# Tidying in the mixer builder: the step schedule for early weight splits, the semaphore declarations, a leftover constant, and the entry waits of the S5 rotation tables

A Trainium2 kernel in raw Bass, reviewed for correctness before it was run.

## The reference

~~~python
import math
import jax, jax.numpy as jnp
from jax import lax
import numpy as np
D_MODEL = 1024
BATCH = 1
SEQ = 1024
DEPTH = 1
EPS = 1e-6
MEM_LEN = 256
RET_HEADS = 4
RET_DK = 128
RET_DV = 128
RET_QK_WIDTH = RET_HEADS * RET_DK
RET_V_WIDTH = RET_HEADS * RET_DV
RET_CHUNK = 128
ROPE_BASE = 10000.0
S5_GROUPS = 16
S5_GROUP_DIM = 16
S5_STATE = 64
S5_WIDTH = S5_GROUPS * S5_GROUP_DIM
S5_DT_MIN = 0.001
S5_DT_MAX = 0.1
MEM_HEADS = 4
MEM_HEAD_DIM = 64
MEM_WIDTH = MEM_HEADS * MEM_HEAD_DIM
N_BRANCHES = 3
IN_SPLITS = (RET_QK_WIDTH, RET_QK_WIDTH, RET_V_WIDTH, RET_V_WIDTH, S5_WIDTH, MEM_WIDTH, N_BRANCHES * D_MODEL)
IN_COLS = sum(IN_SPLITS)
PEER_HEADS = 8
PEER_NKEYS = 128
PEER_EXPERTS = PEER_NKEYS * PEER_NKEYS
PEER_QDIM = 256
PEER_HALF = PEER_QDIM // 2
PEER_TOPK = 16
PEER_BLOCK = 128
kernel_name = "hybrid_retention_s5_memattn_peer_block"
def _rms_norm(x, gain):
    xf = x.astype(jnp.float32)
    y = xf * lax.rsqrt(jnp.mean(xf * xf, axis=-1, keepdims=True) + EPS)
    return (y * gain.astype(jnp.float32)).astype(x.dtype)
def _rope(x, positions):
    half = x.shape[-1] // 2
    inv_freq = ROPE_BASE ** (-jnp.arange(half, dtype=jnp.float32) / half)
    ang = positions.astype(jnp.float32)[..., None] * inv_freq
    cos = jnp.cos(ang)[:, :, None, :]
    sin = jnp.sin(ang)[:, :, None, :]
    xf = x.astype(jnp.float32)
    x1, x2 = xf[..., :half], xf[..., half:]
    return jnp.concatenate([x1 * cos - x2 * sin, x1 * sin + x2 * cos], axis=-1)
def _retention(q, k, v):
    bsz, seq, nh, dk = q.shape
    dv = v.shape[-1]
    c = RET_CHUNK
    nc = seq // c
    log_gamma = jnp.log1p(-jnp.exp2(-5.0 - jnp.arange(nh, dtype=jnp.float32)))
    pos = jnp.arange(c, dtype=jnp.float32)
    rel = pos[:, None] - pos[None, :]
    decay_intra = jnp.exp(jnp.where((rel >= 0)[None], rel[None] * log_gamma[:, None, None], -jnp.inf))
    q = q.reshape(bsz, nc, c, nh, dk)
    k = k.reshape(bsz, nc, c, nh, dk)
    v = v.reshape(bsz, nc, c, nh, dv)
    scores = jnp.einsum("bnihd,bnjhd->bnhij", q, k) * decay_intra
    inner = jnp.einsum("bnhij,bnjhe->bnihe", scores, v)
    k_dec = k * jnp.exp((c - 1.0 - pos)[:, None] * log_gamma[None, :])[:, :, None]
    kv = jnp.einsum("bnjhd,bnjhe->nbhde", k_dec, v)
    chunk_decay = jnp.exp(c * log_gamma)[None, :, None, None]
    def step(state, kv_n):
        return state * chunk_decay + kv_n, state
    _, prev = lax.scan(step, jnp.zeros((bsz, nh, dk, dv), jnp.float32), kv)
    q_dec = q * jnp.exp((pos + 1.0)[:, None] * log_gamma[None, :])[:, :, None]
    cross = jnp.einsum("bnihd,nbhde->bnihe", q_dec, prev)
    return (inner + cross).reshape(bsz, seq, nh, dv)
def _complex_linear_op(e1, e2):
    ar1, ai1, br1, bi1 = e1
    ar2, ai2, br2, bi2 = e2
    return (ar2 * ar1 - ai2 * ai1,
            ar2 * ai1 + ai2 * ar1,
            ar2 * br1 - ai2 * bi1 + br2,
            ar2 * bi1 + ai2 * br1 + bi2)
def _s5(u, a_re, a_im, log_dt, b_re, b_im, c_re, c_im, d, w_glu):
    bsz, seq, _ = u.shape
    f32 = jnp.float32
    uf = u.astype(f32).reshape(bsz, seq, S5_GROUPS, S5_GROUP_DIM)
    a_re = a_re.astype(f32)
    a_im = a_im.astype(f32)
    dt = jnp.exp(log_dt.astype(f32))[:, None]
    mag = jnp.exp(a_re * dt)
    lam_re = mag * jnp.cos(a_im * dt)
    lam_im = mag * jnp.sin(a_im * dt)
    den = a_re * a_re + a_im * a_im
    nr = lam_re - 1.0
    ni = lam_im
    cr = ((nr * a_re + ni * a_im) / den)[..., None]
    ci = ((ni * a_re - nr * a_im) / den)[..., None]
    b_re = b_re.astype(f32)
    b_im = b_im.astype(f32)
    bb_re = cr * b_re - ci * b_im
    bb_im = cr * b_im + ci * b_re
    bu_re = jnp.einsum("bsgh,gph->bsgp", uf, bb_re)
    bu_im = jnp.einsum("bsgh,gph->bsgp", uf, bb_im)
    la_re = jnp.broadcast_to(lam_re, bu_re.shape)
    la_im = jnp.broadcast_to(lam_im, bu_im.shape)
    _, _, x_re, x_im = lax.associative_scan(_complex_linear_op, (la_re, la_im, bu_re, bu_im), axis=1)
    y = (jnp.einsum("bsgp,ghp->bsgh", x_re, c_re.astype(f32))
         - jnp.einsum("bsgp,ghp->bsgh", x_im, c_im.astype(f32)))
    y = y.reshape(bsz, seq, S5_WIDTH) + d.astype(f32) * u.astype(f32)
    y = jax.nn.gelu(y)
    lin, gate = jnp.split(y @ w_glu.astype(f32), 2, axis=-1)
    return lin * jax.nn.sigmoid(gate)
def _memory_attention(q, k, v):
    bsz, seq = q.shape[0], q.shape[1]
    scores = jnp.einsum("bshd,bmhd->bhsm", q.astype(jnp.float32), k.astype(jnp.float32)) * (MEM_HEAD_DIM ** -0.5)
    p = jax.nn.softmax(scores, axis=-1)
    out = jnp.einsum("bhsm,bmhd->bshd", p, v.astype(jnp.float32))
    return out.reshape(bsz, seq, MEM_WIDTH)
def _peer(xn, w_q, keys, u_exp, v_exp):
    bsz, seq, dm = xn.shape
    t = bsz * seq
    xt = xn.reshape(t, dm)
    q = (xt @ w_q).reshape(t, PEER_HEADS, 2, PEER_HALF)
    s = jnp.einsum("thcd,hcnd->thcn", q, keys).astype(jnp.float32)
    s_top, i_top = lax.top_k(s, PEER_TOPK)
    cand_s = (s_top[:, :, 0, :, None] + s_top[:, :, 1, None, :]).reshape(t, PEER_HEADS, PEER_TOPK * PEER_TOPK)
    cand_i = (i_top[:, :, 0, :, None] * PEER_NKEYS + i_top[:, :, 1, None, :]).reshape(t, PEER_HEADS, PEER_TOPK * PEER_TOPK)
    s_fin, sel = lax.top_k(cand_s, PEER_TOPK)
    idx = jnp.take_along_axis(cand_i, sel, axis=-1)
    w = jax.nn.softmax(s_fin, axis=-1)
    nb = t // PEER_BLOCK
    def expert_block(args):
        xb, ib, wb = args
        ug = jnp.take(u_exp, ib, axis=0)
        vg = jnp.take(v_exp, ib, axis=0)
        hid = jnp.einsum("td,thkd->thk", xb, ug).astype(jnp.float32)
        act = jax.nn.gelu(hid) * wb
        return jnp.einsum("thk,thkd->td", act, vg.astype(jnp.float32))
    out = lax.map(expert_block, (xt.reshape(nb, PEER_BLOCK, dm),
                                 idx.reshape(nb, PEER_BLOCK, PEER_HEADS, PEER_TOPK),
                                 w.reshape(nb, PEER_BLOCK, PEER_HEADS, PEER_TOPK)))
    return out.reshape(bsz, seq, dm)
def setup_inputs(seed: int = 0) -> dict:
    key = jax.random.key(seed)
    ks = jax.random.split(key, 32)
    f32 = jnp.float32
    def nrm(k, shape, scale):
        return jax.random.normal(k, shape, f32) * scale
    def gain(k, shape):
        return 1.0 + 0.01 * jax.random.normal(k, shape, f32)
    x = nrm(ks[0], (BATCH, SEQ, D_MODEL), 1.0)
    mem = nrm(ks[1], (BATCH, MEM_LEN, D_MODEL), 1.0)
    positions = jnp.arange(SEQ, dtype=jnp.int32)[None, :] + jax.random.randint(ks[2], (BATCH, 1), 0, SEQ, dtype=jnp.int32)
    norm_mix = gain(ks[3], (DEPTH, D_MODEL))
    w_in = nrm(ks[4], (DEPTH, D_MODEL, IN_COLS), D_MODEL ** -0.5)
    norm_mem = gain(ks[5], (DEPTH, D_MODEL))
    w_mem_kv = nrm(ks[6], (DEPTH, D_MODEL, 2 * MEM_WIDTH), D_MODEL ** -0.5)
    s5_a_re = -0.5 + 0.01 * jax.random.normal(ks[7], (DEPTH, S5_GROUPS, S5_STATE), f32)
    s5_a_im = math.pi * jnp.arange(S5_STATE, dtype=f32) + 0.01 * jax.random.normal(ks[8], (DEPTH, S5_GROUPS, S5_STATE), f32)
    s5_log_dt = jax.random.uniform(ks[9], (DEPTH, S5_GROUPS), f32, minval=math.log(S5_DT_MIN), maxval=math.log(S5_DT_MAX))
    s5_b_re = nrm(ks[10], (DEPTH, S5_GROUPS, S5_STATE, S5_GROUP_DIM), (2 * S5_GROUP_DIM) ** -0.5)
    s5_b_im = nrm(ks[11], (DEPTH, S5_GROUPS, S5_STATE, S5_GROUP_DIM), (2 * S5_GROUP_DIM) ** -0.5)
    s5_c_re = nrm(ks[12], (DEPTH, S5_GROUPS, S5_GROUP_DIM, S5_STATE), S5_STATE ** -0.5)
    s5_c_im = nrm(ks[13], (DEPTH, S5_GROUPS, S5_GROUP_DIM, S5_STATE), S5_STATE ** -0.5)
    s5_d = nrm(ks[14], (DEPTH, S5_WIDTH), 1.0)
    s5_w_glu = nrm(ks[15], (DEPTH, S5_WIDTH, 2 * S5_WIDTH), S5_WIDTH ** -0.5)
    w_branch_ret = nrm(ks[16], (DEPTH, RET_V_WIDTH, D_MODEL), RET_V_WIDTH ** -0.5)
    w_branch_s5 = nrm(ks[17], (DEPTH, S5_WIDTH, D_MODEL), S5_WIDTH ** -0.5)
    w_branch_mem = nrm(ks[18], (DEPTH, MEM_WIDTH, D_MODEL), MEM_WIDTH ** -0.5)
    w_out = nrm(ks[19], (DEPTH, D_MODEL, D_MODEL), D_MODEL ** -0.5)
    norm_ffn = gain(ks[20], (DEPTH, D_MODEL))
    peer_w_q = nrm(ks[21], (DEPTH, D_MODEL, PEER_HEADS * PEER_QDIM), D_MODEL ** -0.5)
    peer_keys = nrm(ks[22], (DEPTH, PEER_HEADS, 2, PEER_NKEYS, PEER_HALF), PEER_HALF ** -0.5)
    peer_u = nrm(ks[23], (DEPTH, PEER_EXPERTS, D_MODEL), D_MODEL ** -0.5)
    peer_v = nrm(ks[24], (DEPTH, PEER_EXPERTS, D_MODEL), PEER_HEADS ** -0.5)
    norm_final = gain(ks[25], (D_MODEL,))
    return {"x": x, "mem": mem, "positions": positions, "norm_mix": norm_mix, "w_in": w_in,
            "norm_mem": norm_mem, "w_mem_kv": w_mem_kv, "s5_a_re": s5_a_re, "s5_a_im": s5_a_im,
            "s5_log_dt": s5_log_dt, "s5_b_re": s5_b_re, "s5_b_im": s5_b_im, "s5_c_re": s5_c_re,
            "s5_c_im": s5_c_im, "s5_d": s5_d, "s5_w_glu": s5_w_glu, "w_branch_ret": w_branch_ret,
            "w_branch_s5": w_branch_s5, "w_branch_mem": w_branch_mem, "w_out": w_out,
            "norm_ffn": norm_ffn, "peer_w_q": peer_w_q, "peer_keys": peer_keys, "peer_u": peer_u,
            "peer_v": peer_v, "norm_final": norm_final}
def reference(x, mem, positions, norm_mix, w_in, norm_mem, w_mem_kv, s5_a_re, s5_a_im,
              s5_log_dt, s5_b_re, s5_b_im, s5_c_re, s5_c_im, s5_d, s5_w_glu, w_branch_ret,
              w_branch_s5, w_branch_mem, w_out, norm_ffn, peer_w_q, peer_keys, peer_u,
              peer_v, norm_final):
    bsz, seq, _ = x.shape
    offsets = [int(o) for o in np.cumsum(IN_SPLITS)[:-1]]
    h = x
    for l in range(DEPTH):
        n = _rms_norm(h, norm_mix[l])
        z = n @ w_in[l]
        q_r, k_r, v_r, g_r, u_s5, q_m, gates = jnp.split(z, offsets, axis=-1)
        q_r = _rope(q_r.reshape(bsz, seq, RET_HEADS, RET_DK), positions)
        k_r = _rope(k_r.reshape(bsz, seq, RET_HEADS, RET_DK), positions) * (RET_DK ** -0.5)
        v_r = v_r.reshape(bsz, seq, RET_HEADS, RET_DV).astype(jnp.float32)
        ret = _retention(q_r, k_r, v_r)
        ret = ret * lax.rsqrt(jnp.mean(ret * ret, axis=-1, keepdims=True) + EPS)
        ret = ret.reshape(bsz, seq, RET_V_WIDTH) * jax.nn.silu(g_r.astype(jnp.float32))
        ssm = _s5(u_s5, s5_a_re[l], s5_a_im[l], s5_log_dt[l], s5_b_re[l], s5_b_im[l],
                  s5_c_re[l], s5_c_im[l], s5_d[l], s5_w_glu[l])
        mem_n = _rms_norm(mem, norm_mem[l])
        k_m, v_m = jnp.split(mem_n @ w_mem_kv[l], 2, axis=-1)
        mattn = _memory_attention(q_m.reshape(bsz, seq, MEM_HEADS, MEM_HEAD_DIM),
                                  k_m.reshape(bsz, MEM_LEN, MEM_HEADS, MEM_HEAD_DIM),
                                  v_m.reshape(bsz, MEM_LEN, MEM_HEADS, MEM_HEAD_DIM))
        gate_r, gate_s, gate_m = jnp.split(jax.nn.sigmoid(gates.astype(jnp.float32)), N_BRANCHES, axis=-1)
        merged = (gate_r * (ret @ w_branch_ret[l])
                  + gate_s * (ssm @ w_branch_s5[l])
                  + gate_m * (mattn @ w_branch_mem[l]))
        h = h + (merged @ w_out[l]).astype(h.dtype)
        h = h + _peer(_rms_norm(h, norm_ffn[l]), peer_w_q[l], peer_keys[l], peer_u[l], peer_v[l]).astype(h.dtype)
    return _rms_norm(h, norm_final)
_drawn_inputs = setup_inputs
def setup_inputs(seed=0):
    import zlib
    import numpy as np
    out = dict(_drawn_inputs(seed))
    spreads = {}
    factors = {'norm_mix': 3.79,
     'norm_mem': 8.0,
     's5_a_re': 200.0,
     'norm_ffn': 25.651,
     'norm_final': 175.963,
     's5_a_im': 46.952,
     's5_log_dt': 48.456,
     's5_b_re': 62.024,
     's5_b_im': 60.752,
     's5_c_re': 62.536,
     's5_c_im': 61.664}
    for name, (base, spread) in spreads.items():
        noise = np.random.default_rng([zlib.crc32(name.encode()), seed]).standard_normal(out[name].shape)
        drawn = base * np.exp(spread * noise) if base else spread * noise
        out[name] = __import__('jax').numpy.asarray(drawn.astype(out[name].dtype))
    for name, factor in factors.items():
        out[name] = (out[name] * factor).astype(out[name].dtype)
    return out
~~~

## The kernel before

This version passed the check below.

Parts that the change does not touch are left out, as marked.

~~~python
import math
from contextlib import ExitStack
import numpy as np
import concourse.bass as bass
from concourse import mybir
F32 = mybir.dt.float32
BF16 = mybir.dt.bfloat16
I32 = mybir.dt.int32
U32 = mybir.dt.uint32
ALU = mybir.AluOpType
ACT = mybir.ActivationFunctionType
AX = mybir.AxisListType
P = 128
SEQ, D = 1024, 1024
TB = SEQ // P
KD = D // P
MEM = 256
EPS = 1e-6
HALF = 512
RH, RD = 4, 128
S5T = 8
MH, MD = 4, 64
Q0, K0, V0, G0, U0, GATE0 = 0, 512, 1024, 1536, 2048, 2560
MAGIC = 12582912.0
TWO_PI_HI, TWO_PI_MID, TWO_PI_LO = 6.28125, 0.0019350051879882812, 3.0199159819e-07
PI_BELOW = 3.1415925
GAMMA = [1.0 - 2.0 ** (-5.0 - h) for h in range(RH)]
def constants():
# ... lines 29 to 36 left out
    rows = [np.eye(P), decay.reshape(P, RH * P), kfac, qfac, np.tile(inv, (P, 1)),
            np.tile(np.arange(P, dtype=np.float64), (P, 1)),
            np.tile(np.arange(50, dtype=np.float64), (P, 1))]
    return np.ascontiguousarray(np.concatenate(rows, 1).astype(np.float32))
C_ID, C_DEC, C_KF, C_QF, C_INV, C_IOTA, C_IOTA50 = 0, 128, 640, 644, 648, 712, 840
C_COLS = 890
QUARTERS = 4
def mixer_steps():
    main = [("z", ct, hf) for hf in range(2) for ct in range(4)]
    for hp in range(2):
        for tb in range(TB):
# ... lines 48 to 56 left out
        for tb in range(TB):
            at = 2 * (first + hp * 16 + 2 * tb)
            put(at + 4, ("turn", hp, tb))
            put(at + 6, ("score", hp, tb))
            put(at + 7, ("mix", hp, tb))
            put(at + 10, ("flip", hp, tb))
    chain = [(tb, mp) for tb in range(TB) for mp in range(2)]
    for c, (tb, mp) in enumerate(chain):
        for k, name in enumerate(("ascore", "aturn", "amix", "aflip")):
            put(2 * first + 7 + 4 * c + k, (name, tb, mp))
    for s in range(S5T):
        at = 2 * first + 6 * s
        if s:
            put(at - 2, ("tables", s, 0))
            put(at - 1, ("tables", s, 1))
            put(at, ("tables", s, 2))
        for hf in range(2):
            put(at + 2 * hf, ("bu", s, hf))
            put(at + 2 * hf + 1, ("scan", s, hf))
            put(at + 2 * hf + 2, ("states", s, hf))
            put(at + 3 * hf + 6, ("y", s, hf))
    glu = 2 * first + 6 * S5T + 8
    put(glu, ("glu", 0))
    put(glu + 2, ("glu", 1))
    last = {}
    steps = []
    plan = split_plan()
    def splits(n):
        return [("split", n, i) for i in range(4)]
    steps += [("xturn", tb, kh) for tb in range(4) for kh in range(2)] + [("param", 0)]
    for m, unit in enumerate(main):
        small = extra.pop(2 * m, []) + extra.pop(2 * m + 1, [])
        if m < first:
            steps.append(unit)
            assert not small
        else:
            n = len(small)
            pieces = plan.get(m, [])
            pieces = [None] * (QUARTERS - len(pieces)) + pieces
            for q in range(QUARTERS):
                steps.append(("open", unit, q) if q < QUARTERS - 1 else unit)
                steps += small[n * q // QUARTERS:n * (q + 1) // QUARTERS]
                steps += [pieces[q]] if pieces[q] else []
        steps += [("xturn", tb, kh) for tb in {1: (4,), 2: (5, 6), 3: (7,)}.get(m, ()) for kh in range(2)]
        if m in (1, 2):
            steps += splits(1)[2 * m - 2:2 * m]
        if m == 3:
            steps += [("param", 1)]
        if m in (4, 7):
            steps += splits(2)[:2] if m == 4 else splits(2)[2:]
        if m == 6:
            steps += [("mturn", mt, kh) for mt in range(2) for kh in range(2)]
        if m == 7:
            steps += [("bturn", s) for s in range(0, S5T, 2)] + [("tables", 0, part) for part in range(3)]
        if m == 10:
            steps += [("mk", 0), ("mk", 1), ("mv", 0), ("mv", 1)]
        if unit[0] == "gate" and unit[2] == 2 and unit[3] >= 2:
            steps.append(("gturn", unit[1], unit[3] - 2))
            if unit[3] == TB - 1:
                if unit[1] == 1:
                    steps += [("gturn", 1, TB - 2), ("gturn", 1, TB - 1)]
        if unit[0] == "gate" and unit[1] == 1 and unit[2] == 0 and unit[3] < 2:
            steps.append(("gturn", 0, TB - 2 + unit[3]))
    assert not extra, extra
    steps += [("out", dh, tb) for dh in range(2) for tb in range(TB)]
    return steps
LOADS = [("z", None, ("z", 3, 1)), ("qk", 0, ("qk", 0, TB - 1)), ("vg", 0, ("vg", 0, TB - 1)),
         ("mem", None, ("mv", 1)), ("qk", 1, ("qk", 1, TB - 1)), ("vg", 1, ("vg", 1, TB - 1))]
LOADS += [("gate", (dh, br), ("gate", dh, br, TB - 1)) for dh in range(2) for br in range(3)]
LOADS += [("out", dh, ("out", dh, TB - 1)) for dh in range(2)]
LOAD_NO = {(k, a): n for n, (k, a, _) in enumerate(LOADS)}
BUFFER = [2, 0, 1, 2, 2, 0, 1, 2, 0, 1, 2, 0, 1, 2]
def split_plan():
    plan = {}
    for m, n in ((13, 4), (25, 6), (39, 7), (43, 8), (48, 9), (56, 10), (64, 11), (72, 12), (80, 13)):
        for i in range(4):
            plan.setdefault(m + i, []).append(("split", n, i))
    plan[22] = [("split", 5, 0)]
    plan[23] = [("split", 5, i) for i in (1, 2, 3)]
    for m, row in ((37, 4), (38, 5), (39, 6), (40, 7), (44, 0), (45, 1), (46, 2), (47, 3)):
        plan.setdefault(m, []).append(("split", "br", row))
    return plan
MAIN = ("z", "qk", "vg", "gate")
OWN_BANK = ("bu", "y", "split", "param", "open", "tables", "scan", "states")
def build_mixer(nc, ins, h_sb, root_h, gain_h, mem_map):
    steps = mixer_steps()
    main_no = {s: n for n, s in enumerate([s for s in steps if s[0] in MAIN])}
    misc_no = {s: n for n, s in enumerate([s for s in steps if s[0] not in MAIN + OWN_BANK])}
    gate_no = {s: n for n, s in enumerate([s for s in steps if s[0] == "gate"])}
    bu_no = {s: n for n, s in enumerate([s for s in steps if s[0] == "bu"])}
    chain_no = {(tb, mp): 2 * tb + mp for tb in range(TB) for mp in range(2)}
    turn_no = {(hp, tb): hp * TB + tb for hp in range(2) for tb in range(TB)}
    ctx = ExitStack()
    ctx.enter_context(nc.allow_non_contiguous_dma("small parameter columns"))
    at = {k: v for k, v in mem_map.items()}
    def sb(region, name, shape, dt=F32):
        size = int(np.prod(shape[1:])) * (2 if dt == BF16 else 4)
        off = at[region]
        at[region] = off + (size + 31) // 32 * 32
        assert at[region] <= mem_map[region] + mem_map[region + "_size"], (region, name, at[region] - mem_map[region])
        return nc.alloc_sbuf_tensor_at(name, shape, dt, offset=off)
    def sem(name):
        return ctx.enter_context(nc.semaphore(name))
# ... lines 160 to 198 left out
    rope = sb("tmp", "rope", [P, 2, TB, 64])
    bsrc = sb("tmp", "bsrc", [P, 2, S5T, P])
    btmp = sb("tmp", "btmp", [P, 2, S5T, P])
    again("tmp", 5120)
    qk = sb("tmp", "qk", [P, 2, HALF])
    vg = sb("tmp", "vg", [P, 2, HALF])
    qkr = sb("tmp", "qkr", [P, HALF])
    kdec = sb("tmp", "kdec", [P, 2, 256])
    sT = sb("tmp", "sT", [P, 256])
    ret = sb("tmp", "ret", [P, 256])
    state = sb("tmp", "state", [P, RH, P])
    pT = sb("tmp", "pT", [P, HALF])
    mo = sb("tmp", "mo", [P, P])
    junk = sb("tmp", "junk", [P, P])
    again("tmp")
    merT_lo = sb("tmp", "merT_lo", [P, 4, TB, 2, P], BF16)
    gp = sb("tmp", "gp", [P, 2, HALF])
    xr = sb("tmp", "xr", [P, 2, HALF])
    sg = sb("sg", "sg", [P, 2, HALF])
    rt = sb("sg", "rt", [P, 2, 256])
    main_ps = [ctx.enter_context(nc.psum_tensor(f"main{i}", [P, HALF], F32)) for i in range(2)]
    misc_ps = [ctx.enter_context(nc.psum_tensor(f"misc{i}", [P, HALF], F32)) for i in range(2)]
    bu_ps = [ctx.enter_context(nc.psum_tensor(f"bu{i}", [P, HALF], F32)) for i in range(2)]
    p_ps = bu_ps
    y_ps = [ctx.enter_context(nc.psum_tensor(f"y{i}", [P, HALF], F32)) for i in range(2)]
    x_in = [sem(f"x_in{i}") for i in range(TB)]
    con_in = sem("con_in")
    par_in = sem("par_in")
    gain_in = sem("gain_in")
    hgain_in = sem("hgain_in")
    b_in = sem("b_in")
    c_in = sem("c_in")
    mem_in = sem("mem_in")
    wfull_in = sem("wfull_in")
    staged = [sem(f"staged{i}") for i in range(2)]
    split_hi, split_done = sem("split_hi"), sem("split_done")
    nh_done, nl_done = sem("nh_done"), sem("nl_done")
    xr_in = [sem(f"xr_in{i}") for i in range(2)]
    hsq_done, hrs_done = sem("hsq_done"), sem("hrs_done")
    sq_done = sem("sq_done")
    rs_done = sem("rs_done")
    n_ready = sem("n_ready")
    main_full, main_out = sem("main_full"), sem("main_out")
    misc_full, misc_out = sem("misc_full"), sem("misc_out")
    p_full, p_out = sem("p_full"), sem("p_out")
    bu_full, bu_out = sem("bu_full"), sem("bu_out")
    y_full = sem("y_full")
    scan_done = sem("scan_done")
    rows_used, half_used = sem("rows_used"), sem("half_used")
    xst_ready, xsi_ready = sem("xst_ready"), sem("xsi_ready")
    half_ready = sem("half_ready")
    bb_ready = sem("bb_ready")
    cneg_ready = sem("cneg_ready")
    ydu_ready = sem("ydu_ready")
    gelu_ready = sem("gelu_ready")
    exp_ready = sem("exp_ready")
    gsig_ready = sem("gsig_ready")
    lam_ready = sem("lam_ready")
    ang_ready = sem("ang_ready")
    rope_ready = sem("rope_ready")
    rot_done = sem("rot_done")
    kdec_done = sem("kdec_done")
    vgate_done = sem("vgate_done")
    ret_done = sem("ret_done")
    retraw_done = sem("retraw_done")
    sg_ready = sem("sg_ready")
    glu_tanh = sem("glu_tanh")
    merged_done = sem("merged_done")
    dchain, pchain, achain = sem("dve_step"), sem("pool_step"), sem("act_step")
    split_no = {s: n for n, s in enumerate([s for s in steps if s[0] == "split"])}
    def weights(eng, kind, arg):
        n = LOAD_NO[(kind, arg)]
        eng.wait_ge(split_done, split_no[("split", n, 3)] + 1)
        return wring[BUFFER[n]]
    def branch_weights(eng, row):
        eng.wait_ge(split_done, split_no[("split", "br", row)] + 1)
    STAGED, per = {}, [0, 0]
    for s in [s for s in steps if s[0] == "split"]:
        per[split_no[s] % 2] += 2 if s[1] != "br" and LOADS[s[1]][0] in ("qk", "vg") else 1
        STAGED[s] = 16 * per[split_no[s] % 2]
    def split_target(s):
        _, n, i = s
        if n == "br":
            return wbr[:, i, 0, :], wbr[:, i, 1, :]
        w = wring[BUFFER[n]][:, 2 * i:2 * i + 2, :, :]
        return w[:, :, 0, :], w[:, :, 1, :]
    def split_source(s):
        t = stage[:, split_no[s] % 2, :]
        return t if s[1] == "br" else t.rearrange("p (k n) -> p k n", k=2)
    def target_free(eng, s):
        _, n, i = s
        if n == "br":
            for last in (("glu", 1),) if i >= 4 else (("aflip", TB - 1, 1), ("flip", 1, TB - 1)):
                eng.wait_ge(misc_out, misc_no[last] + 1)
            return
        before = [m for m in range(n) if BUFFER[m] == BUFFER[n]]
        if before:
            done_by_pe(eng, LOADS[before[-1]][2])
        if n in (1, 2):
            done_by_pe(eng, ("xturn", TB // 2 * n - 1, 1))
    def done_by_pe(eng, step):
        if step[0] in MAIN:
            eng.wait_ge(main_full, main_no[step] + 1)
        else:
            eng.wait_ge(misc_full, misc_no[step] + 1)
    SC = {"ct": 0, "ln": 1}
    (S_ARE, S_AIM, S_LDT, S_DT, S_MAG, S_TH, S_COS, S_SIN, S_LRE, S_LIM, S_DEN, S_CR, S_CI,
     S_T0, S_T1, S_T2, S_T3, S_D, S_POS, S_CN, S_SN, S_POSI) = range(22)
    block = ctx.enter_context(nc.Block())
    @block.sync
    def _(sp):
        w_in = ins["w_in"].rearrange("(k p) n -> p k n", p=P)
        w_out = ins["w_out"].rearrange("(k p) n -> p k n", p=P)
        for tb in range(TB):
            if tb == TB // 2:
                sp.dma_start(wfull[:, :, :], w_in[:, :, U0:U0 + HALF]).then_inc(wfull_in, 16)
            sp.dma_start(xs[:, tb, :], ins["x"][tb * P:(tb + 1) * P, :]).then_inc(x_in[tb], 16)
            if tb == 0:
                sp.dma_start(con[:, :], ins["consts"]).then_inc(con_in, 16)
            if tb == 1:
                for k, name in ((S_ARE, "s5_a_re"), (S_AIM, "s5_a_im"), (S_LDT, "s5_log_dt"), (S_D, "s5_d")):
                    sp.dma_start(small[:, k, 0:ins[name].shape[1]], ins[name]).then_inc(par_in, 16)
                sp.dma_start(small[:, S_POSI, :].bitcast(I32), ins["positions"]).then_inc(par_in, 16)
        sp.dma_start(gain_h[:, :], ins["norm_ffn"]).then_inc(hgain_in, 16)
        sp.dma_start(mem_x[:, :, :], ins["mem"].rearrange("(b p) n -> p b n", p=P)).then_inc(mem_in, 16)
        for k, name in enumerate(("s5_b_re", "s5_b_im")):
            sp.dma_start(bsrc[:, k, :, :], ins[name]).then_inc(b_in, 16)
        for k, name in enumerate(("s5_c_re", "s5_c_im")):
            sp.dma_start(cT[:, k, :, :], ins[name]).then_inc(c_in, 16)
        sp.dma_start(wglu[:, :, :], ins["s5_w_glu"].rearrange("(k p) n -> p k n", p=P)).then_inc(c_in, 16)
        branch_name = {0: ("w_branch_ret", 0), 4: ("w_branch_s5", 4), 6: ("w_branch_mem", 6)}
        for s in [s for s in steps if s[0] == "split"]:
            k = split_no[s]
            if k >= 2:
                sp.wait_ge(split_done, k - 1)
            dst, ready = stage[:, k % 2, :], staged[k % 2]
            _, n, i = s
            if n == "br":
                name, first = branch_name[0 if i < 4 else 4 if i < 6 else 6]
                sp.dma_start(dst, ins[name][(i - first) * P:(i - first + 1) * P, :]).then_inc(ready, 16)
                continue
            kind, arg, _ = LOADS[n]
            dst = dst.rearrange("p (k n) -> p k n", k=2)
            if kind in ("qk", "vg"):
                for j, base in enumerate((Q0, K0) if kind == "qk" else (V0, G0)):
                    sp.dma_start(dst[:, :, 256 * j:256 * j + 256],
                                 w_in[:, 2 * i:2 * i + 2, base + 256 * arg:base + 256 * arg + 256]).then_inc(ready, 16)
            elif kind == "gate":
                col = GATE0 + (1, 2, 0)[arg[1]] * D + arg[0] * HALF
                sp.dma_start(dst, w_in[:, 2 * i:2 * i + 2, col:col + HALF]).then_inc(ready, 16)
            else:
                sp.dma_start(dst, w_out[:, 2 * i:2 * i + 2, arg * HALF:(arg + 1) * HALF]).then_inc(ready, 16)
            if s == ("split", 2, 3):
                done_by_pe(sp, ("z", 3, 1))
# ... lines 353 to 361 left out
    def _(pool):
# ... lines 363 to 409 left out
        def normed(hp, tb):
# ... lines 411 to 418 left out
            pool.tensor_tensor(ret[:, :], ret[:, :], g, ALU.mult).then_inc(ret_done, 1)
        def imaginary(st, hf):
            n = bu_no[("bu", st, hf)]
            pool.wait_ge(scan_done, n + 1)
            pool.tensor_tensor(prod[:, 2, :], ysc[:, hf, 0, :], tab[:, 1, :], ALU.mult).then_inc(half_used, 1)
            link(pool.tensor_tensor(prod[:, 3, :], ysc[:, hf, 1, :], tab[:, 0, :], ALU.mult))
            pool.wait_ge(half_used, n + 1)
            pool.wait_ge(rows_used, n + 1)
            pool.tensor_tensor(ysc[:, hf, 1, :], prod[:, 2, :], prod[:, 3, :], ALU.add).then_inc(xsi_ready, 1)
        for s in steps:
# ... lines 429 to 434 left out
            if s[0] == "mix":
                normed(s[1], s[2])
            if s[0] == "gate" and s[2] > 0:
                _, dh, br, tb = s
                n = gate_no[s]
                pool.wait_ge(p_out, n + 1)
                pool.tensor_tensor(merged[:, tb, :], merged[:, tb, :], gp[:, n % 2, :], ALU.add).then_inc(merged_done, 1)
            if s[0] == "out" and s[1] == 1:
                tb = s[2]
                pool.wait_ge(hsq_done, tb + 1)
# ... lines 445 to 447 left out
    def _(act):
# ... lines 449 to 480 left out
        for s in steps:
# ... lines 482 to 499 left out
            if s[0] == "z":
                _, ct, hf = s
                act.wait_ge(sq_done, TB)
                act.activation(zT[:, ct, hf * HALF:(hf + 1) * HALF], src, ACT.Copy).then_inc(main_out, 1)
            elif s[0] == "qk":
                n = turn_no[(s[1], s[2])]
# ... lines 506 to 518 left out
            elif s[0] == "gate":
                n = gate_no[s]
                if n >= 2:
                    act.wait_ge(p_out, n - 1)
                else:
                    act.wait_ge(vgate_done, 2 * TB)
                act.activation(sg[:, n % 2, :], src, ACT.Tanh, scale=0.5).then_inc(main_out, 1)
# ... lines 526 to 548 left out
            elif s[0] == "ascore":
                act.wait_ge(misc_out, misc_no[s] + 1)
                act.activation(psc[:, :], psc[:, :], ACT.Exp, scale=MD ** -0.5).then_inc(exp_ready, 1)
            elif s[0] == "y" and s[1] % 4 == 3:
                ct, hf = s[1] // 4, s[2]
                act.wait_ge(ydu_ready, 2 * ct + hf + 1)
                u = zT[:, ct, hf * HALF:(hf + 1) * HALF]
                act.activation(u, u, ACT.Gelu_apprx_tanh).then_inc(gelu_ready, 1)
            elif s[0] == "out" and s[1] == 1:
                tb = s[2]
                act.wait_ge(misc_out, misc_no[s] + 1)
# ... lines 560 to 569 left out
    def _(pe):
# ... lines 571 to 585 left out
        def projection(unit, q):
            kind, arg, tb = unit[0], unit[1:-1], unit[-1]
            if q == 0:
                pe.wait_ge(nl_done, 2 * TB)
                main_free(unit)
                weights(pe, kind, arg[0] if kind != "gate" else arg)
            w = wring[BUFFER[LOAD_NO[(kind, arg[0] if kind != "gate" else arg)]]]
            ps = main_ps[main_no[unit] % 2]
            for kd in range(q * KD // QUARTERS, (q + 1) * KD // QUARTERS):
# ... lines 595 to 597 left out
        for s in steps:
# ... lines 599 to 619 left out
            elif k == "z":
                _, ct, hf = s
                w = wfull
                pe.wait_ge(wfull_in, 16)
                ps = main_free(s)
                pe.wait_ge(misc_out, misc_no[("xturn", 4 * hf + 3, 1)] + 1)
                for kd in range(KD):
                    mm = pe.matmul(ps[:, :], w[:, kd, ct * P:(ct + 1) * P], nT[:, kd, hf * HALF:(hf + 1) * HALF],
                                   start=kd == 0, stop=kd == KD - 1)
                mm.then_inc(main_full, 1)
# ... lines 630 to 720 left out
            elif k == "bu":
                _, st, hf = s
                n = bu_no[s]
                if n:
# ... lines 725 to 727 left out
                for c in range(2):
                    mm = pe.matmul(bu_ps[c][:, :], bbT[:, c, st, :], zT[:, st // 4, hf * HALF:(hf + 1) * HALF],
                                   start=True, stop=True)
                mm.then_inc(bu_full, 1)
            elif k == "y":
                _, st, hf = s
                pe.wait_ge(xst_ready, 2 * st + hf + 1)
                pe.wait_ge(xsi_ready, 2 * st + hf + 1)
                pe.wait_ge(cneg_ready, 1)
                if st == 4:
                    pe.wait_ge(ydu_ready, hf + 1)
                for c in range(2):
                    mm = pe.matmul(y_ps[hf][:, :], cT[:, c, st, :], ysc[:, hf, c, :],
                                   start=st % 4 == 0 and c == 0, stop=st % 4 == 3 and c == 1)
                mm.then_inc(y_full, 1)
            elif k == "glu":
# ... lines 744 to 753 left out
            elif k == "gate":
# ... lines 755 to 759 left out
                src, first, rows = ((zhl[:, 0:2], 4, 2), (zhl[:, 2:4], 6, 2), (retT, 0, 4))[br]
                if tb == 0 and dh == 0:
                    last = (("glu", 1), ("aflip", TB - 1, 1), ("flip", 1, TB - 1))[br]
                    pe.wait_ge(misc_out, misc_no[last] + 1)
# ... lines 764 to 776 left out
            elif k == "out":
# ... lines 778 to 781 left out
                for kd in range(KD):
                    src = merT_lo if kd < 4 else merT_hi
                    mm = three(ps[:, :], lambda i: src[:, kd % 4, tb, i, :], lambda i: w[:, kd, i, :],
                               kd == 0, kd == KD - 1)
                mm.then_inc(misc_full, 1)
    @block.vector
    def _(dve):
# ... lines 789 to 828 left out
            link(tt(sm(S_T0), sm(S_LRE), sm(S_ARE), ALU.mult))
            link(tt(sm(S_T3), sm(S_LIM), sm(S_AIM), ALU.mult))
            link(tt(sm(S_T0), sm(S_T0), sm(S_T3), ALU.add))
            link(tt(sm(S_CR), sm(S_T0), sm(S_DEN), ALU.mult))
            link(tt(sm(S_T0), sm(S_LIM), sm(S_ARE), ALU.mult))
            link(tt(sm(S_T3), sm(S_LRE), sm(S_AIM), ALU.mult))
            link(tt(sm(S_T0), sm(S_T0), sm(S_T3), ALU.subtract))
            link(tt(sm(S_CI), sm(S_T0), sm(S_DEN), ALU.mult))
        def input_matrices():
            dve.wait_ge(sq_done, TB + 2)
            dve.wait_ge(b_in, 32)
            cr = sm(S_CR).unsqueeze(2).to_broadcast([P, S5T, P])
            ci = sm(S_CI).unsqueeze(2).to_broadcast([P, S5T, P])
            re, im, t0, t1 = bsrc[:, 0, :, :], bsrc[:, 1, :, :], btmp[:, 0, :, :], btmp[:, 1, :, :]
            tt(t0, im, ci, ALU.mult)
            link(tt(t1, re, ci, ALU.mult))
            tt(re, re, cr, ALU.mult)
            link(tt(im, im, cr, ALU.mult))
            tt(re, re, t0, ALU.subtract)
            tt(im, im, t1, ALU.add).then_inc(bb_ready, 1)
            dve.wait_ge(c_in, 48)
            ts(cT[:, 1, :, :], cT[:, 1, :, :], -1.0, None, ALU.mult).then_inc(cneg_ready, 1)
            dve.tensor_copy(levels[:, 0, 0, :], sm(S_COS))
            link(dve.tensor_copy(levels[:, 1, 0, :], sm(S_SIN)))
            for k in range(8):
                cn, sn, c2, s2 = levels[:, 0, k, :], levels[:, 1, k, :], levels[:, 0, k + 1, :], levels[:, 1, k + 1, :]
                tt(sm(S_T0), sn, sn, ALU.mult)
                tt(sm(S_T1), cn, sn, ALU.mult)
                link(tt(c2, cn, cn, ALU.mult))
                tt(c2, c2, sm(S_T0), ALU.subtract)
                link(ts(s2, sm(S_T1), 2.0, None, ALU.mult))
            dve.memset(btab[:, 0, :, 0:1], 1.0)
            link(dve.memset(btab[:, 1, :, 0:1], 0.0))
            for k in range(4):
                n = 1 << k
                cn = levels[:, 0, k, :].unsqueeze(2).to_broadcast([P, S5T, n])
                sn = levels[:, 1, k, :].unsqueeze(2).to_broadcast([P, S5T, n])
                c, s_, t0, t1 = btab[:, 0, :, 0:n], btab[:, 1, :, 0:n], btmp[:, 0, :, 0:n], btmp[:, 1, :, 0:n]
                tt(t0, s_, sn, ALU.mult)
                tt(t1, c, sn, ALU.mult)
                tt(btab[:, 0, :, n:2 * n], c, cn, ALU.mult)
                link(tt(btab[:, 1, :, n:2 * n], s_, cn, ALU.mult))
                tt(btab[:, 0, :, n:2 * n], btab[:, 0, :, n:2 * n], t0, ALU.subtract)
                link(tt(btab[:, 1, :, n:2 * n], btab[:, 1, :, n:2 * n], t1, ALU.add))
            for m in range(2):
                dve.wait_ge(rs_done, TB + m + 1)
                ts(mem_x[:, m, :], mem_x[:, m, :], stat[:, 24 + m:25 + m], None, ALU.mult).then_inc(n_ready, 1)
        def tables(st, part):
            if part:
                pass
            elif st:
                dve.wait_ge(xst_ready, 2 * st)
                dve.wait_ge(xsi_ready, 2 * st)
            else:
                done_by_pe(dve, ("z", 3, 1))
                dve.wait_ge(nl_done, 2 * TB)
            c, s_ = tab[:, 0, :], tab[:, 1, :]
            if part == 0:
                link(dve.tensor_copy(tab[:, :, 0:16], btab[:, :, st, :]))
            for k in ((4, 5, 6), (7,), (8,))[part]:
                n = 1 << k
                cn, sn = levels[:, 0, k, st:st + 1], levels[:, 1, k, st:st + 1]
                tmp_c, tmp_s = prod[:, 0, 0:n], prod[:, 1, 0:n]
                ts(tmp_c, s_[:, 0:n], sn, None, ALU.mult)
                link(ts(tmp_s, c[:, 0:n], sn, None, ALU.mult))
                stt(c[:, n:2 * n], c[:, 0:n], cn, tmp_c, ALU.mult, ALU.subtract)
                link(stt(s_[:, n:2 * n], s_[:, 0:n], cn, tmp_s, ALU.mult, ALU.add))
        def pair_out(hi, lo, src, factor=None):
            if factor is None:
                link(dve.tensor_copy(hi, src))
                return tt(lo, src, hi, ALU.subtract)
            link(ts(hi, src, factor, None, ALU.mult))
            return stt(lo, src, factor, hi, ALU.mult, ALU.subtract)
        def copy_out(s, dst, cols=HALF):
            n = misc_no[s]
            dve.wait_ge(misc_full, n + 1)
            dve.tensor_copy(dst, misc_ps[n % 2][:, 0:cols]).then_inc(misc_out, 1)
        dve.wait_ge(gain_in, 16 * 2)
        norm(0)
        for s in steps:
            k = s[0]
            if k in ("xturn", "mturn"):
                n = misc_no[s]
                _, b, kh = s
                if k == "xturn" and kh == 0 and b == TB // 2:
                    norm(b)
                if k == "xturn" and kh == 0 and b + 1 < TB and b + 1 != TB // 2:
                    norm(b + 1)
                dve.wait_ge(misc_full, n + 1)
                dst = (nT if k == "xturn" else memT)[:, 4 * kh:4 * kh + 4, b * P:(b + 1) * P]
                g = gains[:, 0 if k == "xturn" else 1, 4 * kh:4 * kh + 4].unsqueeze(2).to_broadcast([P, 4, P])
                tt(dst, misc_ps[n % 2][:, :].rearrange("p (k t) -> p k t", k=4), g, ALU.mult).then_inc(misc_out, 1)
            elif k == "param":
                (parameters, input_matrices)[s[1]]()
            elif k == "split":
                n = split_no[s]
                dve.wait_ge(split_hi, n + 1)
                hi, lo = split_target(s)
                tt(lo, split_source(s), hi, ALU.subtract).then_inc(split_done, 1)
            elif k == "bturn":
                n = misc_no[s]
                dve.wait_ge(misc_full, n + 1)
# ... lines 931 to 956 left out
            elif k == "mix":
# ... lines 958 to 962 left out
                for h in range(2):
                    kv, st = ps[:, 256 + h * P:256 + (h + 1) * P], state[:, 2 * hp + h, :]
                    if tb == 0:
                        i = dve.tensor_copy(st, kv)
                    else:
                        i = stt(st, st, GAMMA[2 * hp + h] ** P, kv, ALU.mult, ALU.add)
                i.then_inc(misc_out, 1)
            elif k == "flip":
# ... lines 971 to 1002 left out
            elif k == "bu":
                _, st, hf = s
                n = bu_no[s]
                c, sn_t = tab[:, 0, :], tab[:, 1, :]
# ... lines 1007 to 1015 left out
            elif k == "scan":
                _, st, hf = s
                dve.wait_ge(bu_out, bu_no[("bu", st, hf)] + 1)
                tt(prod[:, 0, :], prod[:, 0, :], prod[:, 1, :], ALU.add)
                link(tt(prod[:, 2, :], prod[:, 2, :], prod[:, 3, :], ALU.subtract))
                if st:
                    dve.wait_ge(y_full, 2 * (st - 1) + hf + 1)
                mag = small[:, S_MAG, st:st + 1].to_broadcast([P, HALF])
                if hf == 1:
                    dve.wait_ge(xsi_ready, 2 * st + 1)
                    cn, sn = levels[:, 0, 0, st:st + 1], levels[:, 1, 0, st:st + 1]
                    xr_, xi_ = ysc[:, 0, 0, HALF - 1:HALF], ysc[:, 0, 1, HALF - 1:HALF]
                    tt(small[:, S_T0, 0:1], xi_, sn, ALU.mult)
# ... lines 1029 to 1031 left out
                for c2 in range(2):
                    init = 0.0 if hf == 0 else small[:, S_CN + c2, 1:2]
                    i = dve.tensor_tensor_scan(ysc[:, hf, c2, :], mag, prod[:, 2 * c2, :], init, ALU.mult, ALU.add)
                i.then_inc(scan_done, 1)
            elif k == "states":
                _, st, hf = s
                n = bu_no[("bu", st, hf)]
                dve.wait_ge(scan_done, n + 1)
                tt(prod[:, 0, :], ysc[:, hf, 0, :], tab[:, 0, :], ALU.mult)
                tt(prod[:, 1, :], ysc[:, hf, 1, :], tab[:, 1, :], ALU.mult).then_inc(rows_used, 1)
                dve.wait_ge(rows_used, n + 1)
                dve.wait_ge(half_used, n + 1)
                tt(ysc[:, hf, 0, :], prod[:, 0, :], prod[:, 1, :], ALU.subtract).then_inc(xst_ready, 1)
                dve.wait_ge(xst_ready, n + 1)
            elif k == "y" and s[1] % 4 == 3:
                ct, hf = s[1] // 4, s[2]
                dve.wait_ge(y_full, 2 * s[1] + hf + 1)
                u = zT[:, ct, hf * HALF:(hf + 1) * HALF]
                stt(u, u, small[:, S_D, ct:ct + 1], y_ps[hf][:, :], ALU.mult, ALU.add).then_inc(ydu_ready, 1)
            elif k == "glu":
                hf = s[1]
# ... lines 1053 to 1064 left out
            elif k == "gate":
# ... lines 1066 to 1069 left out
                if br == 0:
# ... lines 1071 to 1074 left out
                    dst = merged[:, tb, :]
                else:
                    if (dh, br, tb) == (0, 1, 0):
                        done_by_pe(dve, ("flip", 1, TB - 1))
# ... lines 1079 to 1100 left out
PH, PK, NK = 8, 16, 128
HC = 2 * PH
PAIRS = [(0, 1, 16), (1, 1, 8), (2, 1, 5), (3, 1, 4), (4, 1, 3), (5, 3, 2), (8, 8, 1)]
NCAND = sum(na * nb for _, na, nb in PAIRS)
NEG = -3.0e38
CH = NK
GT = 16
WT = 64
CG = 4
NW = SEQ // WT
SEL = 6
SEL_END = SEL * TB
HOT_BEGIN = SEL_END + 2
HOT_END = HOT_BEGIN + SEQ // GT
def build_scores(nc, ins, h_sb, root_h, gain, xh, xl, s_sb, u_first, mem_map):
    ctx = ExitStack()
    at = dict(mem_map)
    def sb(region, name, shape, dt=F32):
        size = int(np.prod(shape[1:])) * (2 if dt == BF16 else 4)
        off = at[region]
        at[region] = off + (size + 31) // 32 * 32
        assert at[region] <= mem_map[region] + mem_map[region + "_size"], (region, name)
        return nc.alloc_sbuf_tensor_at(name, shape, dt, offset=off)
    def sem(name):
        return ctx.enter_context(nc.semaphore(name))
# ... lines 1126 to 1132 left out
    main_ps = [ctx.enter_context(nc.psum_tensor(f"q_ps{i}", [P, HALF], F32)) for i in range(2)]
    misc_ps = [ctx.enter_context(nc.psum_tensor(f"t_ps{i}", [P, HALF], F32)) for i in range(2)]
# ... lines 1135 to 1158 left out
    def _(pool):
# ... lines 1160 to 1163 left out
        for n, (tb, kh) in enumerate(turns):
            pool.wait_ge(hi_done, n + 1)
            part = (slice(None), slice(4 * kh, 4 * kh + 4), slice(tb * P, (tb + 1) * P))
            pool.tensor_tensor(xl[part], xnT[:, n % 4, :, :], xh[part], ALU.subtract).then_inc(lo_done, 1)
        pool.wait_ge(wlo_done, 1)
        for n in range(1, HC // 2):
# ... lines 1170 to 1175 left out
    def _(act):
# ... lines 1177 to 1181 left out
        for n, (tb, kh) in enumerate(turns):
            if n == 4:
                weights_high(0)
            act.wait_ge(turned_out, n + 1)
            part = (slice(None), slice(4 * kh, 4 * kh + 4), slice(tb * P, (tb + 1) * P))
            act.activation(xh[part], xnT[:, n % 4, :, :], ACT.Copy).then_inc(hi_done, 1)
        weights_high(1)
        for hc in range(HC):
            for hf in range(2):
                n = 2 * hc + hf
                act.wait_ge(q_full, n + 1)
                if hf and hc % 2 == 0 and 2 <= hc < HC - 2:
                    weights_high(hc // 2 + 1)
                if hf == 0 and hc == HC - 2:
                    act.wait_ge(u_in_ready, 32)
                    for u_in, u_hi, _ in u_first:
# ... lines 1198 to 1202 left out
    def _(pe):
# ... lines 1204 to 1213 left out
        def scores(hc):
            pe.wait_ge(keys_in, 16)
            for g in range(2):
                n = 2 * hc + g
                if n >= 2:
                    pe.wait_ge(s_out, n - 1)
                else:
                    pe.wait_ge(turned_out, 2 * TB)
                pe.wait_ge(q_out, 2 * hc + g + 1)
# ... lines 1223 to 1250 left out
    def _(dve):
# ... lines 1252 to 1256 left out
        for n, (tb, kh) in enumerate(turns):
            if kh == 0 and tb + 1 < TB:
                norm(tb + 1)
            dve.wait_ge(turned, n + 1)
# ... lines 1261 to 1277 left out
def build_hidden(nc, ins, xh, xl, s_sb, g_dram, w_dram, u_first, first, mem_map):
    ctx = ExitStack()
    at = dict(mem_map)
    def sb(region, name, shape, dt=F32):
        size = int(np.prod(shape[1:])) * (2 if dt == BF16 else 4)
        off = at[region]
        at[region] = off + (size + 31) // 32 * 32
        assert at[region] <= mem_map[region] + mem_map[region + "_size"], (region, name)
        return nc.alloc_sbuf_tensor_at(name, shape, dt, offset=off)
    def sem(name):
        return ctx.enter_context(nc.semaphore(name))
# ... lines 1289 to 1314 left out
    hid_ps = [ctx.enter_context(nc.psum_tensor(f"hid_ps{i}", [P, 2, HALF], F32)) for i in range(2)]
    w_ps = [ctx.enter_context(nc.psum_tensor(f"w_ps{i}", [P, HALF], F32)) for i in range(4)]
# ... lines 1317 to 1539 left out
def build_output(nc, ins, h_sb, g_dram, w_dram, first, out, mem_map):
    ctx = ExitStack()
    at = dict(mem_map)
    def sb(region, name, shape, dt=F32):
        size = int(np.prod(shape[1:])) * (2 if dt == BF16 else 4)
        off = at[region]
        at[region] = off + (size + 31) // 32 * 32
        assert at[region] <= mem_map[region] + mem_map[region + "_size"], (region, name)
        return nc.alloc_sbuf_tensor_at(name, shape, dt, offset=off)
    def sem(name):
        return ctx.enter_context(nc.semaphore(name))
# ... lines 1551 to 1561 left out
    ps = [ctx.enter_context(nc.psum_tensor(f"o_ps{i}", [P, HALF], F32)) for i in range(8)]
# ... lines 1563 to 1571 left out
    NG = CH // CG
    TILES = 2 * TB
# ... lines 1574 to 1720 left out
BASE = 16512
# ... lines 1722 to 1728 left out
MIX_MAP = regions(("const", 5.75), ("nt", 32), ("x", 32), ("w", 48), ("stage", 8), ("zt", 16), ("ret", 16),
                  ("s5c", 20), ("tmp", 24), ("sg", 6))
SCORE_MAP = regions(("const", 5.75), ("nt", 32), ("xhl", 32), ("s", 64), ("xnt", 8), ("wst", 16), ("wq", 16),
                    ("keys", 8), ("qt", 8))
HIDDEN_MAP = regions(("const", 5.75), ("nt", 32), ("xhl", 32), ("s", 64), ("g", 8),
                     ("sel", 16), ("hot", 24), ("pad", 8), ("u", 16))
OUT_MAP = regions(("const", 5.75), ("nt", 32), ("b", 160))
def build_program(nc, ins, out):
# ... lines 1737 to 1740 left out
    g_dram = nc.dram_tensor("g_scratch", [CH, P, SEQ], F32).ap()
    w_dram = nc.dram_tensor("w_scratch", [SEQ // WT, P, NK, WT], F32).ap()
# ... lines 1743 to 1782 left out
def kernel(**inputs):
# ... lines 1784 to 1787 left out
    ins = {n: nc.dram_tensor("in_" + n, v.shape, mybir.dt.from_np(v.dtype), kind="ExternalInput").ap()
           for n, v in arrays.items()}
    out = nc.dram_tensor("out", [SEQ, D], F32, kind="ExternalOutput").ap()
# ... lines 1791 to 1794 left out
~~~

## The change

The edit makes the mixer builder easier to read and leaves the emitted program alone. It writes the two places where load 2's split pieces enter the schedule as separate conditions. It declares `rows_used` and `half_used` on their own lines, and drops a semaphore and a small dictionary that are no longer needed. It states the waits at the start of `tables` as two explicit conditions on `part` and `st`.

~~~diff
--- before.py
+++ after.py
@@ -101,10 +101,12 @@
         if m in (1, 2):
             steps += splits(1)[2 * m - 2:2 * m]
         if m == 3:
             steps += [("param", 1)]
-        if m in (4, 7):
-            steps += splits(2)[:2] if m == 4 else splits(2)[2:]
+        if m == 4:
+            steps += splits(2)[:2]
+        if m == 7:
+            steps += splits(2)[2:]
         if m == 6:
             steps += [("mturn", mt, kh) for mt in range(2) for kh in range(2)]
         if m == 7:
             steps += [("bturn", s) for s in range(0, S5T, 2)] + [("tables", 0, part) for part in range(3)]
@@ -243,11 +245,11 @@
     p_full, p_out = sem("p_full"), sem("p_out")
     bu_full, bu_out = sem("bu_full"), sem("bu_out")
     y_full = sem("y_full")
     scan_done = sem("scan_done")
-    rows_used, half_used = sem("rows_used"), sem("half_used")
+    rows_used = sem("rows_used")
+    half_used = sem("half_used")
     xst_ready, xsi_ready = sem("xst_ready"), sem("xsi_ready")
-    half_ready = sem("half_ready")
     bb_ready = sem("bb_ready")
     cneg_ready = sem("cneg_ready")
     ydu_ready = sem("ydu_ready")
     gelu_ready = sem("gelu_ready")
@@ -300,9 +302,8 @@
         if step[0] in MAIN:
             eng.wait_ge(main_full, main_no[step] + 1)
         else:
             eng.wait_ge(misc_full, misc_no[step] + 1)
-    SC = {"ct": 0, "ln": 1}
     (S_ARE, S_AIM, S_LDT, S_DT, S_MAG, S_TH, S_COS, S_SIN, S_LRE, S_LIM, S_DEN, S_CR, S_CI,
      S_T0, S_T1, S_T2, S_T3, S_D, S_POS, S_CN, S_SN, S_POSI) = range(22)
     block = ctx.enter_context(nc.Block())
     @block.sync
@@ -873,14 +874,12 @@
             for m in range(2):
                 dve.wait_ge(rs_done, TB + m + 1)
                 ts(mem_x[:, m, :], mem_x[:, m, :], stat[:, 24 + m:25 + m], None, ALU.mult).then_inc(n_ready, 1)
         def tables(st, part):
-            if part:
-                pass
-            elif st:
+            if part == 0 and st:
                 dve.wait_ge(xst_ready, 2 * st)
                 dve.wait_ge(xsi_ready, 2 * st)
-            else:
+            if part == 0 and st == 0:
                 done_by_pe(dve, ("z", 3, 1))
                 dve.wait_ge(nl_done, 2 * TB)
             c, s_ = tab[:, 0, :], tab[:, 1, :]
             if part == 0:
~~~

## The check

The check is the build for the chip, then a run in the instruction-level simulator with its race detector on. The run must end, and the outputs must be finite and agree with the reference within bounds. The ways it can end:

A. it passes
B. a data race: two accesses to the same memory (SBUF, PSUM or DRAM) that nothing orders, a PSUM bank conflict among them
C. a semaphore race: a wait that different increments can meet, or an increment or clear that is not ordered with a wait and can change what the wait sees
D. deadlock or hang: instructions wait on each other for ever, whether the build finds the cycle, the simulator stops, or the run times out
E. NaN or inf turns up in an output or on the way
F. wrong values: finite, but they differ from the reference by more than the check allows
G. a read of memory that was never written or still holds another tile's data, or an access out of bounds
H. the build refuses the kernel: no space, an operand or instruction that the hardware rules do not allow, or a check of the builder such as low-precision accumulation
I. the chip stops the program with an error

## The review, before the run

**Schedule.** The old code ran under `if m in (4, 7)` and added `splits(2)[:2]` for 4 and `splits(2)[2:]` for 7. The two new conditions add the same slices at the same point of the loop body, before the `m == 6` and `m == 7` blocks. `steps` is therefore the same list.

Everything numbered from it is also unchanged: `split_no`, `misc_no`, `main_no`, `bu_no` and the staging parity `split_no[s] % 2`. Pieces 0 and 1 follow z unit 4, and pieces 2 and 3 follow unit 7. `("split", 2, 3)` still exists for the `sp` test and for `weights`, which waits for `split_no[("split", n, 3)] + 1`.

**`tables` waits.** `part` takes only 0, 1 and 2, and `st` takes 0 to 7.
- For part 1 or 2, the old branch was `pass`; both new conditions are false.
- For part 0 with `st > 0`, both versions wait for `xst_ready` and `xsi_ready` at `2 * st`.
- For part 0 with `st == 0`, both versions wait for `("z", 3, 1)` and for `nl_done` at `2 * TB`.

No case falls through both conditions and none takes both, so Vector emits the same waits in the same order.

**Are those waits enough?** `bu_no` is `2*st + hf`, and each state step raises `xst_ready` (Vector) and `xsi_ready` (Pool) once. The second half of tile st-1 is number 2·st−1, so the count `2 * st` means both halves are finished.
- Pool's reads of `tab` in `imaginary` end before `xsi_ready` rises, so rewriting `tab` is ordered behind them.
- Pool's reads of `prod[:, 2]` and `prod[:, 3]` precede the same increment. The table scratch is rows 0 and 1, which only Vector uses in `states`.
- Parts 1 and 2 follow part 0 in Vector's stream. Pool cannot touch the new tile's `tab` before that tile's `scan_done`, so they need no wait of their own.
- No self-deadlock arises. `("states", s-1, 1)` sits at 2·first + 6s − 2, the same slot as `("tables", s, 0)`, and was put there one trip earlier, so Vector's own increment precedes its wait.

**`rows_used`, `half_used`.** They are created in the same order with the same names, one per line. Pool raises `half_used` and Vector raises `rows_used` once for each of 16 (st, hf) pairs. Each wait is for `n + 1`, so counts and waits match. In-place writes of `ysc[:, hf, 0, :]` and `ysc[:, hf, 1, :]` remain behind both.

**Removed names.** `half_ready` has no `then_inc` or `wait_ge` in any visible line. The state handshake visibly runs on `scan_done`, `rows_used`, `half_used`, `xst_ready` and `xsi_ready`, with no role left for it. `SC` has no visible reader; the parameter columns are addressed through the `S_*` indices.

If an omitted line still used either name, building would stop with a NameError. The likeliest places are the omitted lines of the `bu` and `scan` branches and the omitted Pool and Scalar bodies. This is the spot that deserves the least trust, because those lines cannot be read here.

**Semaphore numbering.** The visible mixer declarations come to 64 before and 63 after, far below the 256 that the Trainium skill's overview page gives for a NeuronCore. Later semaphores may receive other numbers. This matters only if a later phase reuses a number, for instance without an ordered clear. An unused semaphore gave no such protection by design, and the sequence of the rest is unchanged.

**Memory and numerics.** No `sb` call, PSUM tensor, shape, dtype, access pattern or arithmetic instruction changes. SBUF offsets, PSUM banks, accumulation flags and first writes stay as in the version that passed, so uninitialised reads, bank conflicts and value drift have no new source.

Chances: A 95%, B 1%, C 1%, D 0.5%, E 0.2%, F 0.5%, G 0.3%, H 1.3%, I 0.2%.

Forecast: A

## The result

The version passed the check.

## Which parts matter

Each of these was run through the same check:

- the change without its part at lines 105 to 106 (from `if m in (4, 7):`) of the kernel before: passed the check
- the change without its part at lines 247 to 249 (from `rows_used, half_used = sem("rows_used"), sem("half_used")`) of the kernel before: passed the check
- the change without its part at lines 304 to 304 (from `SC = {"ct": 0, "ln": 1}`) of the kernel before: passed the check

## Why

The change passes because the program it builds keeps the same schedule, waits and memory layout. The visible edits remove only two names that the build never needed.

**Schedule.** The old line `steps += splits(2)[:2] if m == 4 else splits(2)[2:]` ran only for `m` 4 and 7. The new conditions append the same slices at the same place in the loop body. `split_no` is therefore unchanged, as is the staging half `split_no[s] % 2`.

The order matters because `weights` waits for `split_no[("split", n, 3)] + 1`, that is, for piece 3 alone, on the footing that pieces 0 to 2 come earlier. Had the two slices been exchanged, piece 3 of load 2 would be numbered before pieces 0 and 1. That wait would then no longer cover those two pieces (not run). Losing the second slice would leave `("split", 2, 3)` out of `split_no`, and the lookup would fail while building (not run).

**Entry waits of `tables`.** There are three cases to match:
- Parts 1 and 2 took `pass` before and match neither condition now.
- Part 0 with `st` from 1 to 7 waits for `2 * st` on `xst_ready` and `xsi_ready`, as before.
- Part 0 with `st` 0 waits for `done_by_pe(dve, ("z", 3, 1))` and `nl_done` at 16, as before.

The wait that matters most here is the one on `xsi_ready`. Part 0 overwrites `tab[:, :, 0:16]`, while Pool in `imaginary` reads `tab[:, 1, :]` and then `tab[:, 0, :]`. Before this point, in `states`, Vector has already waited on `half_used`. That semaphore rises on Pool's first product and says nothing about the second.

`xsi_ready` rises on the sum of both products, so it covers both reads. For tile `st - 1`, half 1, the number is `2*st - 1`, and its increment brings the count to exactly `2 * st`. A wait for `2 * st - 1`, or one moved to part 1, would leave Pool's second read of the table unordered against Vector's write, unless some other wait happened to intervene (not run).

The wait on `xst_ready` repeats one that Vector has already made: `states` ends with `dve.wait_ge(xst_ready, n + 1)`, which is `2 * st` for that half.

**Semaphores.** `rows_used` and `half_used` are created in the same order under the same names. Each rises once in each of 16 (tile, half) pairs and is awaited at `n + 1`. Without `half_ready` the mixer's visible declarations fall from 64 to 63. The run without that part of the change, which keeps `half_ready`, also passed, so both allocations of semaphores are clean under the check.

**Removed names.** A line run during the build that still used `half_ready` or `SC` would have raised a NameError. The full version was built and passed, so no line that executes needs either.

**What the runs settle.** The kernel before passed, the full change passed, and the change passed with each of three parts left out. None of those three parts was needed to hide a fault in the rest. No run leaves out the `tables` part alone: its equivalence rests on the three cases above, together with the passes before and after. The runs do not compare instruction streams, so the sameness of the program is read from the code. They also do not show which semaphore numbers were assigned.

## On a chip

No run on a chip is shown, so a simulator pass leaves open any behaviour that appears only in silicon, and, apart from semaphore numbers that may have shifted, the change alters no visible instruction that could make this differ from the version before. The Trainium skill's PSUM page says that the written-bits are all set at the start of a runtime process and then carry over from whatever ran earlier on the core in that process; the visible accumulation groups in the `bu`, `y` and `z` steps begin with a `start` matmul, but the omitted ones cannot be judged here.

## The review in hindsight

The forecast was right. The deciding step was to enumerate the inputs of `tables`, with the finding that "Vector emits the same waits in the same order." The clause before it, "No case falls through both conditions", is wrong as worded: parts 1 and 2 meet neither condition, as the review's own first bullet says, and that matches the old `pass`. Together with the finding that `steps` is the same list, this reduces the change to two removed names.

The review also put its distrust in the proper place. The likeliest failure left for the diff to bring was a NameError from an omitted line, and the passing build closes that.

It checked that the count `2 * st` means both halves are finished, and that the state step precedes the table step in Vector's stream, which rules out a self-deadlock. Its count of 64 and 63 declarations agrees with the code.

One other sentence is weak: "An unused semaphore gave no such protection by design" is asserted, not traced. The run that keeps `half_ready` is better evidence, since the kernel passes with it and without it.

## What to carry to other kernels

When a chain of conditions around semaphore waits is rewritten, list every value the arguments take and check that each case emits the same waits in the same order. When a list that numbers steps is rearranged, check that the order is unchanged, because a wait for the last piece covers the earlier ones only if they keep lower numbers. When a semaphore or constant is deleted, search the whole builder for the name; a completed build shows that no executed line still needs it, provided that the name has no other definition in scope.
